# A change to a kernel

A Trainium2 kernel in raw Bass for eight cores. Each change is traced through the code before it is run; then its result is given, and at the end why.

## The inputs

From the reference program:

~~~python
D_MODEL = 1024
BATCH = 4
SEQ = 4096
DEPTH = 1
CONV_WIDTH = D_MODEL // 2
CONV_K = 3
DIFF_HEADS = 4
DIFF_HEAD_DIM = 64
DIFF_V_DIM = 2 * DIFF_HEAD_DIM
DIFF_WIDTH = DIFF_HEADS * DIFF_V_DIM
N_BRANCHES = 2
IN_COLS = 3 * CONV_WIDTH + 3 * DIFF_WIDTH + N_BRANCHES * D_MODEL
D_FF = 4 * D_MODEL
Q_BLOCK = 128
RMS_EPS = 1e-6
kernel_name = "hybrid_shortconv_diffattn_gated_merge"
def setup_inputs(seed: int = 0) -> dict:
    key = jax.random.key(seed)
    ks = jax.random.split(key, 20)
    f32 = jnp.float32
    nrm = lambda k, shape, s: (jax.random.normal(k, shape, f32) * s)
    gain = lambda k, shape: 1.0 + 0.05 * jax.random.normal(k, shape, f32)
    return {
        "x": jax.random.normal(ks[0], (BATCH, SEQ, D_MODEL), f32),
        "norm_mix_g": gain(ks[1], (DEPTH, D_MODEL)),
        "w_in": nrm(ks[2], (DEPTH, D_MODEL, IN_COLS), D_MODEL ** -0.5),
        "b_gate": nrm(ks[3], (DEPTH, N_BRANCHES * D_MODEL), 0.02),
        "conv_w": nrm(ks[4], (DEPTH, CONV_K, CONV_WIDTH), CONV_K ** -0.5),
        "lambda_q1": nrm(ks[5], (DEPTH, DIFF_HEAD_DIM), 0.1),
        "lambda_k1": nrm(ks[6], (DEPTH, DIFF_HEAD_DIM), 0.1),
        "lambda_q2": nrm(ks[7], (DEPTH, DIFF_HEAD_DIM), 0.1),
        "lambda_k2": nrm(ks[8], (DEPTH, DIFF_HEAD_DIM), 0.1),
        "subln_g": gain(ks[9], (DEPTH, DIFF_V_DIM)),
        "w_a_out": nrm(ks[10], (DEPTH, CONV_WIDTH, D_MODEL), CONV_WIDTH ** -0.5),
        "w_b_out": nrm(ks[11], (DEPTH, DIFF_WIDTH, D_MODEL), DIFF_WIDTH ** -0.5),
        "w_o": nrm(ks[12], (DEPTH, D_MODEL, D_MODEL), D_MODEL ** -0.5),
        "norm_mlp_g": gain(ks[13], (DEPTH, D_MODEL)),
        "w_mlp_in": nrm(ks[14], (DEPTH, D_MODEL, D_FF), D_MODEL ** -0.5),
        "w_mlp_out": nrm(ks[15], (DEPTH, D_FF, D_MODEL), D_FF ** -0.5),
        "norm_final_g": gain(ks[16], (D_MODEL,)),
    }
~~~

## The kernel

This version passes the check below. Parts that the changes do not touch are left out, as marked.

~~~python
import math
import numpy as np
import ml_dtypes
import concourse.bass as bass
import concourse.mybir as mybir
from concourse.bass_utils import run_bass_kernel_spmd
F32 = mybir.dt.float32
BF16 = mybir.dt.bfloat16
AF = mybir.ActivationFunctionType
ALU = mybir.AluOpType
D = 1024
SEQ = 4096
BATCH = 4
SLOPES = [2.0 ** (-8.0 * (h + 1) / 4) for h in range(4)]
LAM_INIT = 0.8 - 0.6 * math.exp(-0.3 * 0)
EPS = 1e-6
K1 = 1024
C_BTAB, C_GMIX, C_GMLP, C_BG, C_CW, C_GSUB, C_OM, C_LAM = 0, 160, 168, 176, 192, 204, 205, 206
C_ID = 206 + 256
NCONST = C_ID + 128
XT_SLOT = {0: 1, 4: 0, 1: 2, 5: 0, 2: 0, 6: 1, 3: 2, 7: 1}
FIRST_BLOCKS = (0, 4)
PIECES = ((0, 1), (1, 1), (2, 2), (4, 2), (6, 2))
class Signal:
    def __init__(self, nc, name, step=1):
        self.sem, self.name, self.step, self.n, self.given = nc.alloc_semaphore(name), name, step, 0, 0
        self.at = {}
    def plan(self, key):
        assert key not in self.at, (self.name, key)
        self.n += self.step
        self.at[key] = self.n
    def __getitem__(self, key):
        return self.at[key]
    def inc(self, key):
        self.given += self.step
        assert self.at[key] == self.given, (self.name, key, self.at[key], self.given)
        return self.sem, self.step
class Engine:
    def __init__(self, eng):
        self.e, self.seen = eng, {}
    def wait_ge(self, signal, value):
        if self.seen.get(signal.name, 0) < value:
            self.seen[signal.name] = value
            self.e.wait_ge(signal.sem, value)
class Area:
    def __init__(self, big, lo, hi):
        self.big, self.p, self.hi = big, lo, hi
    def take(self, shape, dt):
        n = math.prod(shape)
        nb = (n * (4 if dt == F32 else 2) + 31) // 32 * 32
        lo = self.p
        self.p += nb
        assert self.p <= self.hi, (shape, self.p, self.hi)
        ap = self.big[:, lo // 2:(lo + nb) // 2]
        if dt == F32:
            ap = ap.bitcast(F32)
        ap = ap[:, 0:n]
        if len(shape) == 2:
            ap = ap.rearrange("p (a b) -> p a b", a=shape[0])
        elif len(shape) == 3:
            ap = ap.rearrange("p (a b c) -> p a b c", a=shape[0], b=shape[1])
        return ap
class Planner:
    def __init__(self):
        self.steps = []
        self.us, self.rank, self.after, self.engine, self.bytes = {}, {}, {}, {}, {}
# ... lines 67 to 70 left out
        self.bank, self.before, self.holder = {}, {}, {}
# ... lines 72 to 92 left out
    def step(self, name, engine, us, after=(), rank=5, mb=0.0):
        assert name not in self.us, name
        self.us[name], self.rank[name], self.engine[name], self.bytes[name] = us, rank, engine, mb
        self.after[name] = [a for a in after if a is not None]
    def describe(self):
        self.loads()
        self.projections()
        self.convolution()
        self.heads()
        self.gates()
        self.mlp()
# ... lines 104 to 130 left out
        for n, key in enumerate(rows):
# ... lines 132 to 153 left out
    def squares_of(self, key):
        return ("halo_sq",) if key == "halo" else ("tok_sq",) + key
# ... lines 156 to 259 left out
    def gates(self):
        s = self.step
        s(("wb_fold",), "dve", 2.6, [("wb_ld",), ("lam2",)], 4)
        for i in range(4):
# ... lines 264 to 280 left out
            for t in range(4):
                T = 4 * i + t
# ... lines 283 to 296 left out
    def mlp(self):
# ... lines 298 to 306 left out
        for b in range(4):
# ... lines 308 to 315 left out
                s(("relu2", b, fc), "dve", 0.43, [("mi_out", b, fc)] + ([("mo", b - 1, 3, 1)] if b else []), 2)
            for t in range(4):
                T = 4 * b + t
                old = [("out_st", T - 3)] if T >= 3 else [("zsq", 15), ("gxb", 15), ("xm_st", 15), ("xm_st", 14),
                                                         ("xm_st", 13)]
                s(("mx_ld", T), "sp", 0.5, [("xm_st", T)] + old + ([("mi", b, 8)] if t < 2 else []), 3, mb=0.5)
                for half in range(2):
                    s(("mo", b, t, half), "pe", 6.92, [("relu2", b, fc) for fc in range(32)]
                      + [("w2_ld", k) for k in range(4)])
                    s(("mo_out", b, t, half), "dve", 0.75, [("mo", b, t, half), ("mx_ld", T), ("g_fin", b)], 1)
                s(("msq", T), "act", 1.25, [("mo_out", b, t, 0), ("mo_out", b, t, 1)], 3)
                s(("fstat", T), "dve", 0.2, [("msq", T)], 1)
                s(("fr", T), "pool", 0.6, [("fstat", T)], 0)
                s(("fin", T), "dve", 1.28, [("fr", T), ("gfin_ld",)], 3)
                s(("out_st", T), "sp", 0.5, [("fin", T)], 2, mb=0.5)
    def fillers(self):
        out = [("K_part", blk, c) for c in range(8) for blk in (0, 4)]
        out += [("ss", 0)] + [("V_part", 0, c) for c in range(8)] + [("ss", 4)]
        out += [("V", 4, t) for t in range(4)] + [("bc", 0)] + [("Q", 0, h) for h in range(4)]
        def block(blk):
            return [("K", blk, h) for h in range(4)] + [("V", blk, t) for t in range(4)]
        def own(g):
            return block(g) + [("bc", g)] + [("Q", g, h) for h in range(4)]
        def conv(g):
            out = []
            for ch in range(4):
                out += [("Cc", g, ch)] + ([("Cb", g, ch - 1)] if ch else []) + [("Cv", g, ch)]
            return out + [("Cb", g, 3)]
        out += own(1) + block(5) + [("hn",)] + [("halo", ch) for ch in range(4)] + conv(0)
        out += own(2) + conv(1) + block(6) + own(3) + block(7) + conv(2) + conv(3)
        for i in range(4):
            for dm in range(8):
                for w in range(2):
                    out += [("gate", i, dm, w), ("branch", i, dm, w)]
            out += [("z", i, t, half) for t in range(4) for half in range(2)]
        for b in range(4):
            out += [("mi", b, fc) for fc in range(32)]
            out += [("mo", b, t, half) for t in range(4) for half in range(2)]
        return out
    def play(self):
        for name, after in self.after.items():
            for a in after:
                assert a in self.us, (name, a)
                self.next_of.setdefault(a, []).append(name)
            self.left[name] = len(set(after))
        self.fill = self.fillers()
        for name in list(self.us):
            if self.left[name] == 0:
                self.offer(name)
        self.at = dict(fill=0, scores=0, values=0)
        self.rows64 = False
        total = len([n for n in self.us if not (n[0] in "KV" and n[1] in (0, 4) and (n[0] == "K" or n[1] == 0))])
        while True:
            best = None
            for e in ("pe", "dve", "act", "pool", "sp"):
                c = self.choose_pe() if e == "pe" else self.choose(e)
                if c is not None and (best is None or c[0] < best[0] - 1e-9):
                    best = (c[0], e, c[1])
            if best is None:
                break
            self.begin(*best)
        missing = [n for n in self.us if n not in self.done]
        assert not missing, missing[:20]
    def offer(self, name):
        e = self.engine[name]
        if e == "both":
            self.open["act"].append(name)
            self.open["dve"].append(name)
        elif e != "pe":
            self.open[e].append(name)
    def ready(self, name):
        return max([self.done[a] - self.early(name, a) for a in self.after[name]], default=0.0)
    @staticmethod
    def early(name, a):
        if name[0] == "z" and a[0] == "sum":
            return a[2] * 0.216
        if name[0] == "mo" and a[0] == "relu2":
            return a[2] * 0.216
        if name[0] == "mo" and a[0] == "w2_ld":
            return (0.0, 1.3, 3.9, 5.6)[a[1]]
        return 0.0
# ... lines 397 to 412 left out
    def bank_time(self, b):
        held = self.holder.get(b)
        if held is None:
            return 0.0
        out = self.leaves(held, b)
        return self.done.get(out)
    @staticmethod
    def leaves(held, b):
        kind = held[0]
        if kind == "scores":
            return ("exp",) + held[1:]
        if kind == "heads":
            return ("take",) + held[1:]
        return (kind + "_out",) + held[1:]
    def fill_banks(self, name):
        if self.at["values"] == 0 and self.at["scores"] == 0:
            return list(range(8))
        if self.at["values"] == len(self.values):
            return [7, 0, 1, 2, 3, 4, 5, 6]
        out = (name[0] + "_out",) + name[1:]
        return [7, 2, 3, 0, 1] if all(a == name or a in self.done for a in self.after[out]) else [7]
# ... lines 434 to 469 left out
    def hold(self, key, banks):
        self.bank[key] = banks[0]
        self.before[key] = [(b, self.holder[b]) for b in banks if b in self.holder]
        for b in banks:
            self.holder[b] = key
# ... lines 475 to 505 left out
        mb = self.bytes[name]
# ... lines 507 to 519 left out
    def over(self, name, t):
        self.done[name] = t
        for n in self.next_of.get(name, ()):
            self.left[n] -= sum(1 for a in set(self.after[n]) if a == name)
            if self.left[n] == 0:
                self.offer(n)
OUT_BY_ACT = ("Cc", "gate", "mi")
def build_program():
    nc = bass.Bass("TRN2", target_bir_lowering=False)
    def din(name, shape, dt=F32):
        return nc.dram_tensor(name, shape, dt, kind="ExternalInput").ap()
    xT_d = din("xT", [8, 128, 4096])
    xs_d = din("xs", [SEQ, D])
# ... lines 533 to 548 left out
    out_d = nc.dram_tensor("out", [2048, D], F32, kind="ExternalOutput").ap()
    def dscr(name, shape, dt):
        return nc.dram_tensor(name, shape, dt, kind="Internal").ap()
# ... lines 552 to 556 left out
    TOT = 212480
    big = nc.alloc_sbuf_tensor("big", [128, TOT // 2], BF16)
    A0 = 7 * K1
    ar = Area(big, 0, A0)
# ... lines 561 to 566 left out
    m05 = ar.take([8], F32)
    hh = ar.take([4, 32], F32)
    xnTh = ar.take([8, 32], BF16)
    ss1 = [ar.take([4], F32) for b in range(9)]
    rs1 = [ar.take([4], F32) for b in range(9)]
    ksc = [ar.take([4], F32) for b in range(8)]
    ss2 = [ar.take([4], F32) for i in range(4)]
    r2q = [ar.take([4], F32) for i in range(4)]
    fst = [ar.take([4], F32) for i in range(4)]
    est = [ar.take([32], F32) for k in range(2)]
    tri01 = cbf[:, 128:256]
    def ccol(c, n=1):
        return cst[:, c:c + n]
    KB = 8 * 1024
    HB = KB + 32 * 260
# ... lines 582 to 584 left out
    def kt(blk, h):
        return kv[h][:, blk * 512:(blk + 1) * 512]
    def vx(h, n):
        return v_all[:, h, n, :]
    A1 = A0 + 4 * HB
    ar = Area(big, A1, TOT)
    PT = [ar.take([2, 512], BF16) for k in range(5)]
# ... lines 592 to 595 left out
    QT = [[ar.take([512], BF16) for h in range(4)] for s in range(2)]
# ... lines 597 to 603 left out
    G_WC = ar.p
    Wc = [ar.take([8, 384], BF16) for c in range(4)]
    G_XT = ar.p
    XT = [ar.take([8, 512], BF16) for s in range(3)]
    G_ST = ar.p
# ... lines 609 to 615 left out
    ar = Area(big, G_WC, G_XT)
    SQ = {b: [ar.take([2, 512], BF16) for q in range(4)] for b in (0, 4)}
    Wg = [None] * 8
    ar = Area(big, G0, G_WC)
# ... lines 620 to 622 left out
    def take_pair(p, area):
        lo = area.p
        Wg[2 * p:2 * p + 2] = [area.take([8, 256], BF16) for d in range(2)]
        wg_pair[p] = big[:, lo // 2:area.p // 2]
    take_pair(0, ar)
    ar = Area(big, G_WC, G_XT)
    take_pair(3, ar)
    Wo = ar.take([8, 1024], BF16)
    ar = Area(big, G_XT, G_ST)
# ... lines 632 to 634 left out
    ar = Area(big, G_ST, TOT)
# ... lines 636 to 643 left out
        ar = Area(big, A0 + h * HB, A0 + (h + 1) * HB)
        W1 += [ar.take([8, 512], BF16) for k in range(2)]
    W2, w2_part = [None] * 32, []
    def take_w2(f, n, area):
        lo = area.p
        W2[f:f + n] = [area.take([1024], BF16) for k in range(n)]
        w2_part.append((f, n, big[:, lo // 2:area.p // 2]))
    take_w2(0, 6, Area(big, A1, SET1))
    m_x2 = [Area(big, SET1, SET0).take([8, 512], BF16), Area(big, SET0, G0).take([8, 512], BF16)]
    ar = Area(big, G0, TOT)
    h2 = [ar.take([512], BF16) for f in range(32)]
    hi = Area(big, ar.p, ar.p + 8 * 2048)
    ar.p = hi.hi
    take_w2(6, 12, ar)
    take_w2(18, 8, hi)
    m_x = [ar.take([1024], F32) for k in range(3)]
    take_w2(26, 6, ar)
    m_jk = ar.take([1024], BF16)
    gfin = ar.take([1024], F32)
    m_r = [ar.take([512], BF16) for k in range(2)]
    ps_all = nc.alloc_psum_tensor("ps_all", [128, 8 * 512], F32)
    def bank(b, n=1):
        return ps_all[:, b * 512:(b + n) * 512]
    Sb = [bank(2 * k, 2).rearrange("p (m n) -> p m n", m=2) for k in range(2)]
    def oview(m, t):
        b, c = (4 + m, t * 130) if t < 3 else (6, m * 130)
        return bank(b)[:, c:c + 129]
    sc = Planner()
    pairs = sc.pairs
    FILLED = Signal(nc, "psum_chunk_filled")
    SCORED = Signal(nc, "scores_filled")
    VALUED = Signal(nc, "values_added")
    OUT_V = Signal(nc, "psum_taken_by_vector")
    OUT_A = Signal(nc, "psum_taken_by_scalar")
    EXP = Signal(nc, "exp_written")
    MASKED = Signal(nc, "mask_applied")
    TAKEN = Signal(nc, "head_output_taken")
    EP = Signal(nc, "head_epilogue_step")
    EPR = Signal(nc, "head_rstd")
    FOLD = Signal(nc, "gain_folded")
    CONST = Signal(nc, "vector_constants")
    LAMX = Signal(nc, "lambda_exp")
    MEMSET = Signal(nc, "pool_constants")
    ASQ = Signal(nc, "squares_summed")
    STAT = Signal(nc, "mean_square")
    RSTD = Signal(nc, "rstd")
    NORMED = Signal(nc, "x_normed")
    HALO = Signal(nc, "halo_gain")
    HALO_A = Signal(nc, "halo_copied")
    TAP = Signal(nc, "conv_tap")
    SUMMED = Signal(nc, "branches_summed")
    ZSQ = Signal(nc, "mixed_squares")
    GXB = Signal(nc, "mlp_input_scaled")
    FIN2 = Signal(nc, "mlp_rstd")
    RELU2 = Signal(nc, "relu_squared")
    MSQ = Signal(nc, "final_squares")
    FSTAT = Signal(nc, "final_mean_square")
    FR = Signal(nc, "final_rstd")
    FIN = Signal(nc, "final_scaled")
    def dma_signal(name):
        return Signal(nc, name, 16)
    CST_LD = dma_signal("constants_loaded")
    WK_LD = [dma_signal("wk_loaded_%d" % q) for q in range(5)]
    WV_LD = [dma_signal("wv_loaded_%d" % q) for q in range(4)]
    WQ_LD = [dma_signal("wq_loaded_%d" % q) for q in range(2)]
    XT_LD = [[dma_signal("x_loaded_%d_%d" % (s, q)) for q in range(5 if s < 2 else 2)] for s in range(3)]
    TOK_LD = [dma_signal("rows_loaded_%d" % s) for s in range(4)]
    XH_LD = dma_signal("halo_loaded")
    WC_LD = [dma_signal("wc_loaded_%d" % c) for c in range(4)]
    SPILL = dma_signal("xn_stored")
    YA_ST = [dma_signal("ya_stored_%d" % k) for k in range(2)]
    ON_ST = dma_signal("on_stored")
    GXN_LD = dma_signal("g_xn_loaded")
    GON_LD = dma_signal("g_on_loaded")
    GYA_LD = dma_signal("g_ya_loaded")
    WG_LD = [dma_signal("wg_loaded_%d" % p) for p in range(4)]
    WA_LD = dma_signal("wa_loaded")
    WB_LD = dma_signal("wb_loaded")
    WO_LD = dma_signal("wo_loaded")
    GMLP_LD = dma_signal("gmlp_loaded")
    GX_LD = [dma_signal("g_x_loaded_%d" % k) for k in range(3)]
    XM_ST = [dma_signal("xm_stored_%d" % k) for k in range(3)]
    X2_ST = dma_signal("x2_stored")
    W1_LD = [dma_signal("w1_loaded_%d" % k) for k in range(8)]
    W2_LD = [dma_signal("w2_loaded_%d" % k) for k in range(4)]
    X2_LD = [dma_signal("x2_loaded_%d" % k) for k in range(2)]
    MX_LD = [dma_signal("m_x_loaded_%d" % k) for k in range(3)]
    GFIN_LD = dma_signal("gfin_loaded")
    OUT_ST = [dma_signal("out_stored_%d" % k) for k in range(3)]
    heads = [(g, h) for g in range(4) for h in range(4)]
    visits = [(n, s) for n in range(len(pairs)) for s in range(2)]
    pt_slot = {v: k % 5 for k, v in enumerate(visits)}
    pt_before = {v: visits[k - 5] if k >= 5 else None for k, v in enumerate(visits)}
    tok_slot = {r: k % 4 for k, r in enumerate(sc.rows)}
    tok_before = {r: sc.rows[k - 4] if k >= 4 else None for k, r in enumerate(sc.rows)}
    conv_units = [(g, ch) for g in range(4) for ch in range(4)]
# ... lines 740 to 742 left out
        key = (kind, *a)
        if kind in ("K", "V", "Q", "ss", "bc", "hn", "halo", "Cc", "Cv", "Cb", "gate", "branch", "z", "mi", "mo"):
            FILLED.plan(key)
        if kind in ("K", "V", "Q"):
            last_kvq = key
        if kind in ("Cc", "Cv", "Cb"):
# ... lines 749 to 799 left out
        elif kind in ("K_part", "V_part") and a[1] == 7:
            for k in range(4):
                FILLED.plan((kind[0], a[0], k))
        elif kind in ("K_out", "V_out"):
            taken_by[kind[0], a[0], a[1]] = OUT_A if a[2] == "act" else OUT_V
            taken_by[kind[0], a[0], a[1]].plan((kind[0], a[0], a[1]))
        elif kind in ("Cc_out", "gate_out", "mi_out"):
            taken_by[(kind[:-4], *a)] = OUT_A
            OUT_A.plan((kind[:-4], *a))
        elif kind in ("ss_out", "bc_out", "Q_out", "hn_out", "halo_out", "Cv_out", "Cb_out", "branch_out", "z_out",
                      "mo_out"):
# ... lines 811 to 840 left out
        elif kind in ("ep1", "ep2", "ep3"):
# ... lines 842 to 892 left out
            FSTAT.plan(a[0])
        elif kind == "fr":
            FR.plan(a[0])
        elif kind == "fin":
            FIN.plan(a[0])
            OUT_ST[a[0] % 3].plan(a[0])
    last_pair = len(pairs) - 1
    last_z = ("z", 3, 3, 1)
    def x_piece(blk, c):
        q = c // 4
        if blk in FIRST_BLOCKS:
            q = next(k for k, (lo, n) in enumerate(PIECES) if lo <= c < lo + n)
        return XT_LD[XT_SLOT[blk]][q]
    def wk_piece(c):
        return WK_LD[next(k for k, (lo, n) in enumerate(PIECES) if lo <= c < lo + n)]
    def w2_piece(f):
        return next(k for k, (lo, n, _) in enumerate(w2_part) if lo <= f < lo + n)
    def tensor_program(eng):
        pe = Engine(eng)
        mm = eng.matmul
        def bank_free(key):
            for b, holder in sc.before[key]:
                if holder[0] == "scores":
                    pe.wait_ge(EXP, EXP[holder[1], holder[2]])
                elif holder[0] == "heads":
                    pe.wait_ge(TAKEN, TAKEN[holder[1], holder[2], "u"])
                else:
                    pe.wait_ge(taken_by[holder], taken_by[holder][holder])
        def chunk_bank(key):
            bank_free(key)
            return bank(sc.bank[key])
        for kind, *a in sc.steps:
# ... lines 925 to 1002 left out
            elif kind == "scores":
# ... lines 1004 to 1007 left out
                S = Sb[sc.bank[key] // 2]
# ... lines 1009 to 1066 left out
            elif kind == "mi":
                b, fc = a
                pe.wait_ge(W1_LD[fc // 4], W1_LD[fc // 4][0])
                pe.wait_ge(X2_LD[b % 2], X2_LD[b % 2][b])
                ps = chunk_bank(key)
                for c in range(8):
                    ins = mm(ps, W1[fc // 4][:, c, (fc % 4) * 128:(fc % 4 + 1) * 128], m_x2[b % 2][:, c, :],
                             start=c == 0, stop=c == 7)
                ins.then_inc(*FILLED.inc(key))
            elif kind == "mo":
                b, t, half = a
                ps = chunk_bank(key)
                for fc in range(32):
                    pe.wait_ge(W2_LD[w2_piece(fc)], W2_LD[w2_piece(fc)][0])
                    pe.wait_ge(RELU2, RELU2[b, fc])
                    ins = mm(ps, h2[fc][:, t * 128:(t + 1) * 128], W2[fc][:, half * 512:(half + 1) * 512],
                             start=fc == 0, stop=fc == 31)
                ins.then_inc(*FILLED.inc(key))
    def scalar_program(eng):
        act = Engine(eng)
        for kind, *a in sc.steps:
            key = (kind, *a)
# ... lines 1089 to 1091 left out
            elif kind == "xsq":
# ... lines 1093 to 1095 left out
                eng.activation(SQ[blk][q].rearrange("p a b -> p (a b)"),
                               XT[XT_SLOT[blk]][:, 2 * q:2 * q + 2, :].rearrange("p a b -> p (a b)"),
                               AF.Square).then_inc(*ASQ.inc(("x", blk, q)))
            elif kind == "tok_sq":
                blk, t = a
# ... lines 1101 to 1103 left out
                eng.activation(junk, xtok[s], AF.Square,
                               accum_out=ss1[blk][:, t:t + 1]).then_inc(*ASQ.inc((blk, t)))
            elif kind == "halo_sq":
                s = tok_slot["halo"]
                act.wait_ge(TOK_LD[s], TOK_LD[s]["halo"])
                act.wait_ge(ASQ, ASQ["halo"] - 1)
                eng.activation(junk[:32], xtok[s][:32], AF.Square,
                               accum_out=ss1[8][:32, 0:1]).then_inc(*ASQ.inc("halo"))
            elif kind == "K_out" and a[2] == "act":
                blk, h, _ = a
                act.wait_ge(FILLED, FILLED["K", blk, h])
                eng.copy(kt(blk, h), bank(sc.bank["K", blk, h])).then_inc(*OUT_A.inc(("K", blk, h)))
            elif kind == "V_out" and a[2] == "act":
# ... lines 1117 to 1119 left out
                eng.activation(v_all[:, :, 4 * blk + t, 0:128],
                               bank(sc.bank["V", blk, t]).rearrange("p (h v) -> p h v", h=4), AF.Copy,
                               scale=rs1[blk][:, t:t + 1]).then_inc(*OUT_A.inc(("V", blk, t)))
            elif kind == "halo_cp":
                ch = a[0]
# ... lines 1125 to 1133 left out
            elif kind == "exp":
# ... lines 1135 to 1138 left out
                S = Sb[sc.bank["scores", n, s] // 2]
# ... lines 1140 to 1154 left out
            elif kind == "gate_out":
# ... lines 1156 to 1163 left out
                eng.activation(g_t[n % 3], bank(sc.bank["gate", i, dm, w]), AF.Tanh,
                               bias=hbg[:, 8 * w + dm:8 * w + dm + 1],
                               scale=0.5).then_inc(*OUT_A.inc(("gate", i, dm, w)))
            elif kind == "zsq":
                T = a[0]
# ... lines 1169 to 1177 left out
                eng.activation(g_jks[i // 2], g_x[T % 3], AF.Square,
                               accum_out=ss2[i][:, t:t + 1]).then_inc(*ZSQ.inc(T))
            elif kind == "mi_out":
                b, fc = a
                n = 32 * b + fc
                act.wait_ge(FILLED, FILLED["mi", b, fc])
                if n < 2:
                    act.wait_ge(GXB, GXB[15])
                else:
                    act.wait_ge(RELU2, RELU2[(n - 2) // 32, (n - 2) % 32])
                eng.activation(m_r[n % 2], bank(sc.bank["mi", b, fc]), AF.Relu).then_inc(*OUT_A.inc(("mi", b, fc)))
            elif kind == "msq":
                T = a[0]
                act.wait_ge(OUT_V, OUT_V["mo", T // 4, T % 4, 0])
                act.wait_ge(OUT_V, OUT_V["mo", T // 4, T % 4, 1])
                if T > 0:
                    act.wait_ge(MSQ, MSQ[T - 1])
                eng.activation(m_jk, m_x[T % 3], AF.Square, accum_out=fst[T % 4][:, 0:1]).then_inc(*MSQ.inc(T))
    def vector_program(eng):
        dve = Engine(eng)
        for kind, *a in sc.steps:
            key = (kind, *a)
            if kind == "lam1":
                dve.wait_ge(CST_LD, CST_LD["cbf"])
                eng.tensor_tensor(lamw[:, 0:64], ccol(C_LAM, 64), ccol(C_LAM + 64, 64),
                                  ALU.mult).then_inc(*CONST.inc("qk1"))
                eng.tensor_tensor(lamw[:, 64:128], ccol(C_LAM + 128, 64), ccol(C_LAM + 192, 64),
                                  ALU.mult).then_inc(*CONST.inc("qk2"))
                dve.wait_ge(CONST, CONST["qk2"])
                eng.reduce_sum(lams[:, 0:2], lamw.rearrange("p (a b) -> p a b", a=2),
# ... lines 1208 to 1237 left out
            elif kind == "Q_out":
# ... lines 1239 to 1243 left out
                eng.tensor_tensor(QT[g % 2][h], bank(sc.bank["Q", g, h]), R_bs[g % 2],
                                  ALU.mult).then_inc(*OUT_V.inc(("Q", g, h)))
            elif kind == "ss_out":
                blk = a[0]
                dve.wait_ge(FILLED, FILLED["ss", blk])
                eng.tensor_scalar(ss1[blk], bank(sc.bank["ss", blk])[:, 0:4], 1.0 / D, EPS, ALU.mult,
                                  ALU.add).then_inc(*OUT_V.inc(("ss", blk)))
            elif kind == "rstd":
                blk = a[0]
# ... lines 1253 to 1365 left out
            elif kind == "ep3":
# ... lines 1367 to 1371 left out
                eng.tensor_tensor(e_b, e_u[n % 2], est[n % 2][:, 16:20].unsqueeze(2).to_broadcast([128, 4, 128]),
                                  ALU.mult).then_inc(*EP.inc(key))
            elif kind == "branch_out":
                i, dm, w = a
# ... lines 1376 to 1378 left out
                eng.scalar_tensor_tensor(g_t[n % 3], g_t[n % 3], 1.0, bank(sc.bank["branch", i, dm, w]), ALU.add,
                                         ALU.mult).then_inc(*OUT_V.inc(("branch", i, dm, w)))
            elif kind == "sum":
                i, dm = a
# ... lines 1383 to 1389 left out
                for w in range(2):
                    dve.wait_ge(OUT_V, OUT_V["branch", i, dm, w])
                eng.tensor_tensor(g_m[dm], g_t[n % 3], g_t[(n + 1) % 3], ALU.add).then_inc(*SUMMED.inc((i, dm)))
            elif kind == "z_out":
                i, t, half = a
                T = 4 * i + t
                x = g_x[T % 3]
                hs = slice(half * 512, (half + 1) * 512)
                dve.wait_ge(GX_LD[T % 3], GX_LD[T % 3][T])
                dve.wait_ge(FILLED, FILLED["z", i, t, half])
                eng.scalar_tensor_tensor(x[:, hs], bank(sc.bank["z", i, t, half]), 0.5, x[:, hs], ALU.mult,
                                         ALU.add).then_inc(*OUT_V.inc(("z", i, t, half)))
            elif kind == "gxb":
                T = a[0]
                for half in range(2):
                    dve.wait_ge(OUT_V, OUT_V["z", T // 4, T % 4, half])
                dve.wait_ge(GMLP_LD, GMLP_LD[0])
                if T > 0:
                    dve.wait_ge(X2_ST, X2_ST[T - 1])
                else:
                    dve.wait_ge(ASQ, ASQ.n)
                eng.tensor_tensor(g_xb, g_x[T % 3], gmlp, ALU.mult).then_inc(*GXB.inc(T))
            elif kind == "g_fin":
                i = a[0]
                for t in range(4):
                    dve.wait_ge(ZSQ, ZSQ[4 * i + t])
                eng.tensor_scalar(ss2[i], ss2[i], 1.0 / D, EPS, ALU.mult, ALU.add).then_inc(*FIN2.inc((i, "mean")))
                dve.wait_ge(FIN2, FIN2[i, "mean"])
                eng.reciprocal(r2q[i], ss2[i]).then_inc(*FIN2.inc(i))
            elif kind == "relu2":
                b, fc = a
                n = 32 * b + fc
                if b > 0:
                    dve.wait_ge(FILLED, FILLED["mo", b - 1, 3, 1])
                dve.wait_ge(OUT_A, OUT_A["mi", b, fc])
                eng.tensor_tensor(h2[fc], m_r[n % 2], m_r[n % 2], ALU.mult).then_inc(*RELU2.inc((b, fc)))
            elif kind == "mo_out":
                b, t, half = a
                T = 4 * b + t
                x = m_x[T % 3]
                hs = slice(half * 512, (half + 1) * 512)
                dve.wait_ge(MX_LD[T % 3], MX_LD[T % 3][T])
                dve.wait_ge(FIN2, FIN2[b])
                dve.wait_ge(FILLED, FILLED["mo", b, t, half])
                eng.scalar_tensor_tensor(x[:, hs], bank(sc.bank["mo", b, t, half]), r2q[b][:, t:t + 1], x[:, hs],
                                         ALU.mult, ALU.add).then_inc(*OUT_V.inc(("mo", b, t, half)))
            elif kind == "fstat":
                f = fst[a[0] % 4]
                dve.wait_ge(MSQ, MSQ[a[0]])
                eng.tensor_scalar(f[:, 1:2], f[:, 0:1], 1.0 / D, EPS, ALU.mult, ALU.add).then_inc(*FSTAT.inc(a[0]))
            elif kind == "fin":
                T = a[0]
                x = m_x[T % 3]
                dve.wait_ge(GFIN_LD, GFIN_LD[0])
                dve.wait_ge(FR, FR[T])
                eng.scalar_tensor_tensor(x, x, fst[T % 4][:, 2:3], gfin, ALU.mult, ALU.mult).then_inc(*FIN.inc(T))
    def pool_program(eng):
        pool = Engine(eng)
        def load(dst, src):
            return eng.dma_start(out=dst, in_=src, max_dma_last_dim=4096)
        def flat(ap):
            return ap.rearrange("p c n -> p (c n)")
        def rstd(dst, mean, n, p=128):
            return eng.tensor_tensor(dst[:p, 0:n], mean[:p, 0:n], m05[:p, 0:n], ALU.pow)
        for kind, *a in sc.steps:
# ... lines 1455 to 1486 left out
            elif kind == "memset":
                eng.memset(m05, -0.5).then_inc(*MEMSET.inc("m05"))
            elif kind == "memset_v":
                eng.memset(v_all[:, :, :, 128:129], 1.0).then_inc(*MEMSET.inc("ones"))
            elif kind == "rstd_p":
                blk = a[0]
                pool.wait_ge(MEMSET, MEMSET["m05"])
                if blk in FIRST_BLOCKS:
                    pool.wait_ge(OUT_V, OUT_V["ss", blk])
                else:
                    pool.wait_ge(STAT, STAT[blk])
                rstd(rs1[blk], ss1[blk], 4).then_inc(*RSTD.inc(blk))
                pool.wait_ge(RSTD, RSTD[blk])
                eng.tensor_scalar_mul(ksc[blk], rs1[blk], 0.125).then_inc(*RSTD.inc(("ksc", blk)))
            elif kind == "xhT_ld":
                load(xnTh, xhT_d.rearrange("p (c t) -> p c t", c=8)).then_inc(*XH_LD.inc(0))
            elif kind == "halo_rstd_p":
                pool.wait_ge(STAT, STAT["halo"])
                rstd(rs1[8], ss1[8], 1, 32).then_inc(*RSTD.inc("halo"))
            elif kind == "wc_ld":
                ch = a[0]
# ... lines 1508 to 1510 left out
            elif kind == "ep_p":
                g, h = a
                e = est[heads.index((g, h)) % 2]
                pool.wait_ge(EP, EP["ep2", g, h])
                eng.tensor_tensor(e[:, 16:20], e[:, 12:16], m05[:, 0:4], ALU.pow).then_inc(*EPR.inc((g, h)))
            elif kind == "wg_ld":
                p = a[0]
# ... lines 1518 to 1548 left out
                    pool.wait_ge(X2_ST, X2_ST[15])
                load(dst, w2_d[:, 1024 * f:1024 * (f + n)]).then_inc(*W2_LD[part].inc(0))
            elif kind == "fr":
                f = fst[a[0] % 4]
                pool.wait_ge(FSTAT, FSTAT[a[0]])
                eng.tensor_tensor(f[:, 2:3], f[:, 1:2], m05[:, 0:1], ALU.pow).then_inc(*FR.inc(a[0]))
    def sync_program(eng):
        sp = Engine(eng)
        for kind, *a in sc.steps:
            key = (kind, *a)
            if kind == "consts_ld":
                eng.dma_start(out=cst, in_=cst_d).then_inc(*CST_LD.inc("cst"))
                eng.dma_start(out=cbf, in_=cbf_d).then_inc(*CST_LD.inc("cbf"))
# ... lines 1562 to 1614 left out
            elif kind == "gx_ld":
                T = a[0]
# ... lines 1617 to 1623 left out
            elif kind == "xm_st":
                T = a[0]
                for half in range(2):
                    sp.wait_ge(OUT_V, OUT_V["z", T // 4, T % 4, half])
                eng.dma_start(out=xm_sp[T * 128:(T + 1) * 128, :], in_=g_x[T % 3]).then_inc(*XM_ST[T % 3].inc(T))
            elif kind == "x2_st":
                T = a[0]
# ... lines 1631 to 1643 left out
            elif kind == "gfin_ld":
                sp.wait_ge(FILLED, FILLED[last_z])
                sp.wait_ge(GXB, GXB[15])
                eng.dma_start(out=gfin, in_=gfin_d.partition_broadcast(128)).then_inc(*GFIN_LD.inc(0))
            elif kind == "mx_ld":
                T = a[0]
# ... lines 1650 to 1655 left out
                else:
                    sp.wait_ge(OUT_ST[s], OUT_ST[s][T - 3])
                eng.dma_start(out=m_x[s], in_=xm_sp[T * 128:(T + 1) * 128, :]).then_inc(*MX_LD[s].inc(T))
            elif kind == "out_st":
                T = a[0]
                sp.wait_ge(FIN, FIN[T])
                eng.dma_start(out=out_d[T * 128:(T + 1) * 128, :], in_=m_x[T % 3]).then_inc(*OUT_ST[T % 3].inc(T))
        for s in range(3):
            sp.wait_ge(OUT_ST[s], OUT_ST[s].n)
    with nc.Block() as block:
        @block.tensor
        def _(eng):
            tensor_program(eng)
        @block.scalar
        def _(eng):
            scalar_program(eng)
        @block.vector
        def _(eng):
            vector_program(eng)
        @block.gpsimd
        def _(eng):
            pool_program(eng)
        @block.sync
        def _(eng):
            sync_program(eng)
    return nc
def _tiles(core):
    par = core % 2
    own = [2 * T + par for T in range(16)]
    oth = [2 * T + 1 - par for T in range(16)]
    return core // 2, own, oth
def _btab(par):
    tab = np.zeros((128, 16, 2, 5), dtype=np.float64)
    part = np.arange(128, dtype=np.float64)
    for d in range(16):
        for s in range(2):
            off = 128 * (par if s == 0 else 1 - par)
            k = 256.0 * (d - 12) + off + part
            tab[:, d, s, 0] = SLOPES[0] * (k - 256.0)
            tab[:, d, s, 1] = SLOPES[0] * (k - 768.0)
            for h in range(1, 4):
                tab[:, d, s, 1 + h] = SLOPES[h] * (k - 512.0)
    return tab.reshape(128, 160).astype(np.float32)
def make_in_maps(inputs):
    f = lambda a: np.ascontiguousarray(np.asarray(a, dtype=np.float32))
    x = f(inputs["x"])
    def rows(w):
        w = f(w)
        return w.reshape(w.shape[0] // 128, 128, w.shape[1]).transpose(1, 0, 2)
# ... lines 1705 to 1724 left out
    for core in range(8):
# ... lines 1726 to 1730 left out
        for T, g in enumerate(own):
# ... lines 1732 to 1738 left out
        m["cst"] = np.ascontiguousarray(np.concatenate([
            _btab(par), col(inputs["norm_mix_g"][0], 8), col(inputs["norm_mlp_g"][0], 8),
            col(inputs["b_gate"][0], 16), cw, f(inputs["subln_g"][0]).reshape(128, 1),
            np.full((128, 1), float(par), np.float32), np.tile(lam[None, :], (128, 1)),
# ... lines 1743 to 1745 left out
def assemble(results):
    out = np.zeros((BATCH, SEQ, D), dtype=np.float32)
    for core in range(8):
        b, own, _ = _tiles(core)
        o = np.asarray(results[core]["out"], dtype=np.float32).reshape(16, 128, D)
        out[b].reshape(32, 128, D)[own] = o
    return out
_NC_CACHE = {}
def kernel(**inputs):
    if "nc" not in _NC_CACHE:
        _NC_CACHE["nc"] = build_program()
    nc = _NC_CACHE["nc"]
    res = run_bass_kernel_spmd(nc, make_in_maps(inputs), core_ids=list(range(8)))
    return assemble(res.results)
~~~

## The check

Each version is built for the chip and then run in the instruction-level simulator with its race detector on. The run must end, and the outputs must be finite and agree with the reference within bounds. A version can fail by a data race, a semaphore race, a deadlock, NaN or inf, wrong values, a read of memory that it has not written, or a refusal by the build. The simulator fills memory that was never written with NaN and refuses most reads of bytes that still belong to an earlier tile.

## Change 1, to the kernel above

~~~diff
--- before.py
+++ after.py
@@ -319,15 +319,29 @@
                 old = [("out_st", T - 3)] if T >= 3 else [("zsq", 15), ("gxb", 15), ("xm_st", 15), ("xm_st", 14),
                                                          ("xm_st", 13)]
                 s(("mx_ld", T), "sp", 0.5, [("xm_st", T)] + old + ([("mi", b, 8)] if t < 2 else []), 3, mb=0.5)
-                for half in range(2):
-                    s(("mo", b, t, half), "pe", 6.92, [("relu2", b, fc) for fc in range(32)]
-                      + [("w2_ld", k) for k in range(4)])
-                    s(("mo_out", b, t, half), "dve", 0.75, [("mo", b, t, half), ("mx_ld", T), ("g_fin", b)], 1)
-                s(("msq", T), "act", 1.25, [("mo_out", b, t, 0), ("mo_out", b, t, 1)], 3)
-                s(("fstat", T), "dve", 0.2, [("msq", T)], 1)
-                s(("fr", T), "pool", 0.6, [("fstat", T)], 0)
-                s(("fin", T), "dve", 1.28, [("fr", T), ("gfin_ld",)], 3)
-                s(("out_st", T), "sp", 0.5, [("fin", T)], 2, mb=0.5)
+                cols = out_cols(T)
+                for half, (lo, hi) in enumerate(cols):
+                    s(("mo", b, t, half), "pe", 6.92 * (hi - lo) / 512 + (0.04 if hi - lo < 512 else 0),
+                      [("relu2", b, fc) for fc in range(32)] + [("w2_ld", k) for k in range(4)])
+                    s(("mo_out", b, t, half), "dve", 0.75 if hi - lo == 512 else 0.42,
+                      [("mo", b, t, half), ("mx_ld", T), ("g_fin", b)], 1)
+                if T < 15:
+                    s(("msq", T), "act", 1.25, [("mo_out", b, t, 0), ("mo_out", b, t, 1)], 3)
+                    s(("fstat", T), "dve", 0.2, [("msq", T)], 1)
+                    s(("fr", T), "pool", 0.6, [("fstat", T)], 0)
+                    s(("fin", T), "dve", 1.28, [("fr", T), ("gfin_ld",)], 3)
+                    s(("out_st", T), "sp", 0.5, [("fin", T)], 2, mb=0.5)
+        s(("last_sq", 0), "act", 0.8, [("mo_out", 3, 3, 0)], 3)
+        s(("last_sq", 1), "act", 0.6, [("mo_out", 3, 3, 1)], 3)
+        s(("last_gain", 0), "dve", 0.69, [("last_sq", 0), ("gfin_ld",)], 3)
+        s(("last_gain", 1), "dve", 0.42, [("last_sq", 1), ("gfin_ld",)], 3)
+        s(("last_part",), "dve", 0.2, [("last_sq", 1)], 3)
+        s(("last_rstd",), "dve", 0.7, [("mo_out", 3, 3, 2), ("last_part",)], 1)
+        s(("last_pow",), "pool", 0.6, [("last_rstd",)], 0)
+        s(("last_fin", "act"), "act", 0.65, [("last_pow",), ("last_gain", 0)], 1)
+        s(("last_fin", "dve"), "dve", 0.65, [("last_pow",), ("last_gain", 1)], 1)
+        s(("last_st", "act"), "act", 0.5, [("last_fin", "act")], 1)
+        s(("last_st", "dve"), "sp", 0.5, [("last_fin", "dve")], 1, mb=0.25)
     def fillers(self):
         out = [("K_part", blk, c) for c in range(8) for blk in (0, 4)]
         out += [("ss", 0)] + [("V_part", 0, c) for c in range(8)] + [("ss", 4)]
@@ -350,7 +364,7 @@
             out += [("z", i, t, half) for t in range(4) for half in range(2)]
         for b in range(4):
             out += [("mi", b, fc) for fc in range(32)]
-            out += [("mo", b, t, half) for t in range(4) for half in range(2)]
+            out += [("mo", b, t, half) for t in range(4) for half in range(len(out_cols(4 * b + t)))]
         return out
     def play(self):
         for name, after in self.after.items():
@@ -523,6 +537,8 @@
             self.left[n] -= sum(1 for a in set(self.after[n]) if a == name)
             if self.left[n] == 0:
                 self.offer(n)
+def out_cols(T):
+    return ((0, 512), (512, 1024)) if T < 15 else ((0, 512), (512, 768), (768, 1024))
 OUT_BY_ACT = ("Cc", "gate", "mi")
 def build_program():
     nc = bass.Bass("TRN2", target_bir_lowering=False)
@@ -572,7 +588,7 @@
     ksc = [ar.take([4], F32) for b in range(8)]
     ss2 = [ar.take([4], F32) for i in range(4)]
     r2q = [ar.take([4], F32) for i in range(4)]
-    fst = [ar.take([4], F32) for i in range(4)]
+    fst = [ar.take([8], F32) for i in range(4)]
     est = [ar.take([32], F32) for k in range(2)]
     tri01 = cbf[:, 128:256]
     def ccol(c, n=1):
@@ -668,6 +684,7 @@
     def oview(m, t):
         b, c = (4 + m, t * 130) if t < 3 else (6, m * 130)
         return bank(b)[:, c:c + 129]
+    l_jk = m_jk[:, 512:768]
     sc = Planner()
     pairs = sc.pairs
     FILLED = Signal(nc, "psum_chunk_filled")
@@ -700,6 +717,9 @@
     FSTAT = Signal(nc, "final_mean_square")
     FR = Signal(nc, "final_rstd")
     FIN = Signal(nc, "final_scaled")
+    LAST = Signal(nc, "last_tile_by_vector")
+    LAST_A = Signal(nc, "last_tile_by_scalar")
+    LAST_R = Signal(nc, "last_tile_rstd")
     def dma_signal(name):
         return Signal(nc, name, 16)
     CST_LD = dma_signal("constants_loaded")
@@ -730,6 +750,7 @@
     MX_LD = [dma_signal("m_x_loaded_%d" % k) for k in range(3)]
     GFIN_LD = dma_signal("gfin_loaded")
     OUT_ST = [dma_signal("out_stored_%d" % k) for k in range(3)]
+    LAST_ST = {e: dma_signal("last_stored_by_" + e) for e in ("act", "dve")}
     heads = [(g, h) for g in range(4) for h in range(4)]
     visits = [(n, s) for n in range(len(pairs)) for s in range(2)]
     pt_slot = {v: k % 5 for k, v in enumerate(visits)}
@@ -896,6 +917,17 @@
         elif kind == "fin":
             FIN.plan(a[0])
             OUT_ST[a[0] % 3].plan(a[0])
+        elif kind in ("last_sq", "last_gain", "last_part"):
+            LAST.plan(key) if kind != "last_sq" else MSQ.plan(("last", a[0]))
+        elif kind == "last_rstd":
+            for k in ("sum", "mean"):
+                LAST.plan(k)
+        elif kind == "last_pow":
+            LAST_R.plan("rstd")
+        elif kind == "last_fin":
+            (LAST if a[0] == "dve" else LAST_A).plan(key)
+        elif kind == "last_st":
+            LAST_ST[a[0]].plan(0)
     last_pair = len(pairs) - 1
     last_z = ("z", 3, 3, 1)
     def x_piece(blk, c):
@@ -1075,11 +1107,12 @@
                 ins.then_inc(*FILLED.inc(key))
             elif kind == "mo":
                 b, t, half = a
-                ps = chunk_bank(key)
+                lo, hi = out_cols(4 * b + t)[half]
+                ps = chunk_bank(key)[:, 0:hi - lo]
                 for fc in range(32):
                     pe.wait_ge(W2_LD[w2_piece(fc)], W2_LD[w2_piece(fc)][0])
                     pe.wait_ge(RELU2, RELU2[b, fc])
-                    ins = mm(ps, h2[fc][:, t * 128:(t + 1) * 128], W2[fc][:, half * 512:(half + 1) * 512],
+                    ins = mm(ps, h2[fc][:, t * 128:(t + 1) * 128], W2[fc][:, lo:hi],
                              start=fc == 0, stop=fc == 31)
                 ins.then_inc(*FILLED.inc(key))
     def scalar_program(eng):
@@ -1193,6 +1226,20 @@
                 if T > 0:
                     act.wait_ge(MSQ, MSQ[T - 1])
                 eng.activation(m_jk, m_x[T % 3], AF.Square, accum_out=fst[T % 4][:, 0:1]).then_inc(*MSQ.inc(T))
+            elif kind == "last_sq":
+                lo, hi = out_cols(15)[a[0]]
+                act.wait_ge(OUT_V, OUT_V["mo", 3, 3, a[0]])
+                act.wait_ge(MSQ, MSQ["last", a[0]] - 1)
+                eng.activation(m_jk[:, 0:hi - lo], m_x[0][:, lo:hi], AF.Square, scale=1.0 / 32.0,
+                               accum_out=fst[3][:, a[0]:a[0] + 1]).then_inc(*MSQ.inc(("last", a[0])))
+            elif kind == "last_fin" and a[0] == "act":
+                act.wait_ge(LAST, LAST["last_gain", 0])
+                act.wait_ge(LAST, LAST_R["rstd"])
+                eng.activation(m_x[0][:, 0:512], m_x[0][:, 0:512], AF.Copy,
+                               scale=fst[3][:, 4:5]).then_inc(*LAST_A.inc(key))
+            elif kind == "last_st" and a[0] == "act":
+                act.wait_ge(LAST_A, LAST_A["last_fin", "act"])
+                eng.dma_start(out=out_d[1920:2048, 0:512], in_=m_x[0][:, 0:512]).then_inc(*LAST_ST["act"].inc(0))
     def vector_program(eng):
         dve = Engine(eng)
         for kind, *a in sc.steps:
@@ -1426,12 +1473,12 @@
             elif kind == "mo_out":
                 b, t, half = a
                 T = 4 * b + t
-                x = m_x[T % 3]
-                hs = slice(half * 512, (half + 1) * 512)
+                lo, hi = out_cols(T)[half]
+                x = m_x[T % 3][:, lo:hi]
                 dve.wait_ge(MX_LD[T % 3], MX_LD[T % 3][T])
                 dve.wait_ge(FIN2, FIN2[b])
                 dve.wait_ge(FILLED, FILLED["mo", b, t, half])
-                eng.scalar_tensor_tensor(x[:, hs], bank(sc.bank["mo", b, t, half]), r2q[b][:, t:t + 1], x[:, hs],
+                eng.scalar_tensor_tensor(x, bank(sc.bank["mo", b, t, half])[:, 0:hi - lo], r2q[b][:, t:t + 1], x,
                                          ALU.mult, ALU.add).then_inc(*OUT_V.inc(("mo", b, t, half)))
             elif kind == "fstat":
                 f = fst[a[0] % 4]
@@ -1443,6 +1490,31 @@
                 dve.wait_ge(GFIN_LD, GFIN_LD[0])
                 dve.wait_ge(FR, FR[T])
                 eng.scalar_tensor_tensor(x, x, fst[T % 4][:, 2:3], gfin, ALU.mult, ALU.mult).then_inc(*FIN.inc(T))
+            elif kind == "last_gain":
+                lo, hi = out_cols(15)[a[0]]
+                x = m_x[0][:, lo:hi]
+                dve.wait_ge(GFIN_LD, GFIN_LD[0])
+                dve.wait_ge(MSQ, MSQ["last", a[0]])
+                eng.tensor_tensor(x, x, gfin[:, lo:hi], ALU.mult).then_inc(*LAST.inc(key))
+            elif kind == "last_part":
+                f = fst[3]
+                dve.wait_ge(MSQ, MSQ["last", 1])
+                eng.tensor_scalar(f[:, 3:4], f[:, 0:1], f[:, 1:2], EPS, ALU.add, ALU.add).then_inc(*LAST.inc(key))
+            elif kind == "last_rstd":
+                f, x = fst[3], m_x[0][:, 768:1024]
+                dve.wait_ge(OUT_V, OUT_V["mo", 3, 3, 2])
+                eng.scalar_tensor_tensor(l_jk, x, 1.0 / 1024.0, x, ALU.mult, ALU.mult,
+                                         accum_out=f[:, 2:3]).then_inc(*LAST.inc("sum"))
+                dve.wait_ge(LAST, LAST["last_part",])
+                dve.wait_ge(LAST, LAST["sum"])
+                eng.tensor_tensor(f[:, 5:6], f[:, 2:3], f[:, 3:4], ALU.add).then_inc(*LAST.inc("mean"))
+            elif kind == "last_fin" and a[0] == "dve":
+                f, x = fst[3], m_x[0]
+                dve.wait_ge(LAST, LAST["last_gain", 1])
+                dve.wait_ge(LAST, LAST_R["rstd"])
+                eng.tensor_scalar_mul(x[:, 512:768], x[:, 512:768], f[:, 4:5])
+                eng.scalar_tensor_tensor(x[:, 768:1024], x[:, 768:1024], f[:, 4:5], gfin[:, 768:1024], ALU.mult,
+                                         ALU.mult).then_inc(*LAST.inc(key))
     def pool_program(eng):
         pool = Engine(eng)
         def load(dst, src):
@@ -1552,6 +1624,10 @@
                 f = fst[a[0] % 4]
                 pool.wait_ge(FSTAT, FSTAT[a[0]])
                 eng.tensor_tensor(f[:, 2:3], f[:, 1:2], m05[:, 0:1], ALU.pow).then_inc(*FR.inc(a[0]))
+            elif kind == "last_pow":
+                f = fst[3]
+                pool.wait_ge(LAST, LAST["mean"])
+                eng.tensor_tensor(f[:, 4:5], f[:, 5:6], m05[:, 0:1], ALU.pow).then_inc(*LAST_R.inc("rstd"))
     def sync_program(eng):
         sp = Engine(eng)
         for kind, *a in sc.steps:
@@ -1660,8 +1736,14 @@
                 T = a[0]
                 sp.wait_ge(FIN, FIN[T])
                 eng.dma_start(out=out_d[T * 128:(T + 1) * 128, :], in_=m_x[T % 3]).then_inc(*OUT_ST[T % 3].inc(T))
+            elif kind == "last_st" and a[0] == "dve":
+                sp.wait_ge(LAST, LAST["last_fin", "dve"])
+                eng.dma_start(out=out_d[1920:2048, 512:1024],
+                              in_=m_x[0][:, 512:1024]).then_inc(*LAST_ST["dve"].inc(0))
         for s in range(3):
             sp.wait_ge(OUT_ST[s], OUT_ST[s].n)
+        for e in ("act", "dve"):
+            sp.wait_ge(LAST_ST[e], LAST_ST[e].n)
     with nc.Block() as block:
         @block.tensor
         def _(eng):
~~~

### Trace

1. The diff, in order.
- `mlp()` and `fillers()`: row tile T=15 gets three column chunks, and `last_*` steps replace its `msq` to `out_st`.
- `out_cols`: a new helper.
- `fst`: grows from 4 to 8 fp32.
- `l_jk`: `m_jk[:, 512:768]`.
- Signals `LAST`, `LAST_A`, `LAST_R` and two `LAST_ST`, with their plans.
- Tensor `mo`: sliced by `lo:hi`.
- Scalar: `last_sq`, `last_fin act`, `last_st act`.
- Vector: `mo_out` sliced; `last_gain`, `last_part`, `last_rstd`, `last_fin dve`.
- Pool: `last_pow`. Sync: `last_st dve` and the two final waits.

2. Chunks. For T=0 to 14, `out_cols` gives (0,512),(512,1024), the old slices. For T=15 it gives (0,512),(512,768),(768,1024), which are 512, 256 and 256 fp32 columns, each within one 2 KiB bank. `mo` writes `chunk_bank(key)[:, 0:hi - lo]` and `mo_out` reads `[:, 0:hi - lo]` of the same bank, so no unwritten column is read. Each chunk has its own `start` at fc=0 and its own held bank. `fillers()` enumerates `len(out_cols(4 * b + t))`, so key ("mo",3,3,2) appears on both sides. `relu2` waits on `("mo", b-1, 3, 1)` only for b-1 of at most 2, where T is at most 11, so chunk 1 is still the last. The banks are consistent.

3. Space. Does `fst` move later buffers? `take` rounds to 32 bytes: 4 fp32 is 16 bytes, rounded to 32, and 8 fp32 is 32. There is no growth.

4. Does removing `fin` for T=15 strand a wait? `OUT_ST[0]` was planned for T = 0, 3, 6, 9, 12, 15; now it stops at 12, and `.n` follows to 5·16 = 80. `mx_ld` 15 needs `OUT_ST[0][12]`, which is planned. The final loop waits on 80 and on 16 for each `LAST_ST`, each of which is planned and incremented once. No stranded wait.

5. `last_sq`. It waits `OUT_V["mo",3,3,a]`, then reads columns 0:512 or 512:768 of `m_x[0]` (15 % 3 = 0). It squares with scale 1/32, so the sum is already divided by 1024. It writes `m_jk[:, 0:512]`, then `[:, 0:256]`, and `fst[3]` columns 0 and 1. The wait `MSQ[...] - 1` covers the preceding Scalar write of `m_jk`. Column 0 and 1 were last used by T=11. Its `fr` feeds `fin` 11 through `FR`. If Vector issues `fin` 11 before the T=15 `mo_out`, the older reads precede; the planner's choice is left out, and `mx_ld` 15 itself waits for `out_st` 12. Nothing printed shows a conflict there.

6. `last_gain`. It multiplies 0:512 and 512:768 in place after `MSQ["last", a]`, so the squares have already read those columns. The gain row is covered by `GFIN_LD`.

7. `last_part` and `last_rstd`. `f[:, 3:4]` is f0 + f1 + EPS after `MSQ["last",1]`; the Scalar increments are ordered by their `MSQ` waits, so both sums have landed. `last_rstd` depends on `last_part` in the planner, so Vector has passed `MSQ["last",1]` before writing `l_jk`; the T=14 square over all 1024 columns of `m_jk` is finished. The later `last_sq` writes touch 0:512, disjoint from 512:768. It reads columns 768:1024 after `OUT_V["mo",3,3,2]`, writes f2, then waits `LAST["last_part",]` and `LAST["sum"]` before adding into f5. The keys match the plan.

8. `last_pow`. Pool waits `LAST["mean"]`, computes `f[:, 4:5]` from `f[:, 5:6]`, and increments `LAST_R.inc("rstd")`. `m05` was set long before. `LAST_R["rstd"]` is therefore 1, the only increment of that semaphore.

9. Who waits for f4? `last_fin act` has `act.wait_ge(LAST, LAST["last_gain", 0])`, then `act.wait_ge(LAST, LAST_R["rstd"])`. The second names semaphore `LAST` with the value 1 taken from `LAST_R`. `LAST` carries five or more Vector increments: `last_gain` 0 and 1, `last_part`, "sum", "mean" and the final one. `LAST["last_gain", 0]` is at least 1, so `Engine.seen` already holds that value and no instruction is even emitted. No wait on `LAST_R` exists anywhere in the diff.

10. Can another wait close it? Scalar's neighbours are `last_sq` 1 (waits `OUT_V`, `MSQ`) and `last_st act` (waits `LAST_A`). None follows Pool's `last_pow`. `LAST["last_gain", 0]` precedes "mean" in time unless the plan places `last_gain` 0 after `last_rstd`; even then it is a Vector increment, and says nothing of Pool's completion. So Scalar's read of `fst[3][:, 4:5]` and Pool's write are unordered.

11. Vector repeats it: `dve.wait_ge(LAST, LAST_R["rstd"])` after `LAST["last_gain", 1]` is again at most an already met value. The two `last_fin dve` instructions read f4 while `last_pow` may not have begun; Vector has only just issued the "mean" add. The Trainium skill's architecture page states that engines run in parallel and synchronise only through semaphores, so the planner's timing orders nothing.

12. What does the early read return? Columns 4:8 of `fst[3]` have no earlier writer, so on an early read the bytes are NaN fill and the result spreads to `out`. That is a consequence of the same missing wait, with the unordered pair as the cause.

13. Remaining places. `last_st act` waits `LAST_A` and stores columns 0:512; `last_st dve` waits the last Vector increment and stores 512:1024. The first `tensor_scalar_mul` carries no increment of its own; the Trainium skill calls the Vector queue strict FIFO, so this is secondary.

14. Weighing. The missing order between Pool's write of f4 and the reads by Scalar and Vector holds on every schedule. NaN from the unwritten column could surface alongside, but the race detector has a definite pair to report. The forecast is a data race, with NaN or an unwritten read as the runner-up label.

Verdict before the run: it fails with a data race (chance of passing: 3 in 100).

### Result

The version read memory that it had not written, or went out of bounds.

~~~text
RuntimeError: Attempt to read data for sbuf tensor big (id: 6) accessed memory that's uninitialized
~~~

## Trying a fix

Steps 9, 11 and 12 found this fault. The message's uninitialized sbuf tensor `big` (id 6) fits `fst[3][:, 4:5]`, though it names no column. Scalar and Vector must both wait for semaphore `LAST_R`, value 1, which only `last_pow` raises.

~~~diff
--- before.py
+++ after.py
@@ -1235,5 +1235,5 @@
             elif kind == "last_fin" and a[0] == "act":
                 act.wait_ge(LAST, LAST["last_gain", 0])
-                act.wait_ge(LAST, LAST_R["rstd"])
+                act.wait_ge(LAST_R, LAST_R["rstd"])
                 eng.activation(m_x[0][:, 0:512], m_x[0][:, 0:512], AF.Copy,
                                scale=fst[3][:, 4:5]).then_inc(*LAST_A.inc(key))
@@ -1512,5 +1512,5 @@
                 f, x = fst[3], m_x[0]
                 dve.wait_ge(LAST, LAST["last_gain", 1])
-                dve.wait_ge(LAST, LAST_R["rstd"])
+                dve.wait_ge(LAST_R, LAST_R["rstd"])
                 eng.tensor_scalar_mul(x[:, 512:768], x[:, 512:768], f[:, 4:5])
                 eng.scalar_tensor_tensor(x[:, 768:1024], x[:, 768:1024], f[:, 4:5], gfin[:, 768:1024], ALU.mult,
~~~

Both readers of column 4 now follow Pool's write, and `seen` holds no earlier `LAST_R` value, so both waits are emitted. No cycle arises: `last_pow` needs only "mean", issued before `last_fin`. The remaining risk is the first `tensor_scalar_mul` of `last_fin dve`, which has no increment; the store relies on the later Vector instruction finishing after it. In-order completion should cover that, so a pass is likely. Chance of passing: 88 in 100.

The patched version passed the check.

The run confirms that the two edited waits together remove the refused read, and that no further fault shows in the check; the patched version was not run on a chip. The patch cures the fault and gives up nothing of the change: the three chunks and the split between Scalar and Vector remain. Neither hunk was tested alone. The `tensor_scalar_mul` without an increment passed as it stands.

## Why change 1 failed

The rule comes from the code: a count orders something only when it is tested on the semaphore it belongs to. Before the change, `dve.wait_ge(FR, FR[T])` kept this rule for the last tile, and `FR` counted Pool's write of column 2. A chip could be harmed too (not run): the Trainium skill's architecture page says engines synchronise only through semaphores, so stale bytes could scale the rows.

The trace in hindsight. Steps 9 to 11 reach the real cause. Step 14 goes wrong in ranking it: "the race detector has a definite pair to report". It assumed that Pool's write would take part before anything stopped the run. Step 12 had already said that column 4 has no earlier writer, and the check lists a read of unwritten memory as its own failure. With Scalar's wait suppressed, its read can precede "mean" if the plan, whose choosing lines are left out, puts `last_gain` 0 before `last_rstd`; Vector's read follows "mean" but waits for nothing from Pool. Either read can stop the run before Pool writes; which of the two readers was refused is not shown. Step 12 also chose NaN spreading to `out`, where the read itself was refused.

Step 12's "Columns 4:8" is loose: column 5 is written by "mean"; only column 4 matters. Step 3 found no growth in bytes, but did not note that columns 4 to 7 were padding that the passing kernel never wrote.

Step 13 passes over the `tensor_scalar_mul` without an increment by citing strict FIFO, which is queue order and not by itself a completion signal. The patched version keeps that line; its run settles nothing about the chip.

To carry over. When a change adds a signal, check at each wait that the semaphore and the indexed value belong to the same signal. If the early read lands on bytes with no earlier writer, an uninitialized read can be reported before a race.
